# A change to a kernel

A Trainium2 kernel in raw Bass. Each change is traced through the code before it is run; then its result is given, and at the end why.

## The inputs

From the reference program:

~~~python
D_MODEL = 2048
BATCH = 1
SEQ = 256
DEPTH = 1
MEM_LEN = 256
LRU_WIDTH = 2048
LRU_BLOCKS = 16
LRU_BLOCK_DIM = LRU_WIDTH // LRU_BLOCKS
CONV_WIDTH = 4
LRU_C = 8.0
DIFF_HEADS = 8
DIFF_HEAD_DIM = 128
DIFF_V_DIM = 2 * DIFF_HEAD_DIM
DIFF_QK_WIDTH = DIFF_HEADS * 2 * DIFF_HEAD_DIM
DIFF_WIDTH = DIFF_HEADS * DIFF_V_DIM
ROT_DIM = DIFF_HEAD_DIM // 4
ROPE_THETA = 500000.0
Q_BLOCK = 128
MEM_HEADS = 4
MEM_HEAD_DIM = 384
MEM_WIDTH = MEM_HEADS * MEM_HEAD_DIM
N_BRANCHES = 3
PEER_HEADS = 8
N_KEYS = 128
N_EXPERTS = N_KEYS * N_KEYS
PEER_TOPK = 16
PEER_KEY_DIM = 256
PEER_SUBKEY_DIM = PEER_KEY_DIM // 2
PEER_TOKEN_BLOCK = 128
DEEPNORM_ALPHA = (2 * DEPTH) ** 0.25
DEEPNORM_BETA = (8 * DEPTH) ** -0.25
LN_EPS = 1e-5
IN_SPLITS = (LRU_WIDTH, LRU_WIDTH, DIFF_QK_WIDTH, DIFF_QK_WIDTH, DIFF_WIDTH, MEM_WIDTH, N_BRANCHES * D_MODEL)
IN_WIDTH = sum(IN_SPLITS)
kernel_name = "hybrid_rglru_diffattn_memxattn_peer"
~~~

The reference program's inputs, by name, type and shape:

~~~text
x: float32 [1, 256, 2048]
mem: float32 [1, 256, 2048]
positions: int32 [1, 256]
w_in: float32 [1, 2048, 17920]
b_gate: float32 [1, 6144]
conv_w: float32 [1, 4, 2048]
conv_b: float32 [1, 2048]
lru_w_a: float32 [1, 2, 16, 128, 128]
lru_b_a: float32 [1, 2, 2048]
lru_w_i: float32 [1, 2, 16, 128, 128]
lru_b_i: float32 [1, 2, 2048]
lru_lambda: float32 [1, 2, 2048]
diff_lambda: float32 [1, 4, 128]
diff_subln: float32 [1, 256]
w_mem_kv: float32 [1, 2048, 3072]
w_branch_lru: float32 [1, 2048, 2048]
w_branch_diff: float32 [1, 2048, 2048]
w_branch_mem: float32 [1, 1536, 2048]
w_out: float32 [1, 2048, 2048]
ln1_g: float32 [1, 2048]
ln1_b: float32 [1, 2048]
peer_w_q: float32 [1, 2048, 2048]
peer_sub_keys: float32 [1, 8, 2, 128, 128]
peer_u: float32 [1, 16384, 2048]
peer_v: float32 [1, 16384, 2048]
ln2_g: float32 [1, 2048]
ln2_b: float32 [1, 2048]
~~~

## The kernel

This version passes the check below. Parts that the changes do not touch are left out, as marked.

~~~python
import math
from contextlib import ExitStack
import concourse.bass as bass
from concourse import mybir
f32, f32r, bf16 = mybir.dt.float32, mybir.dt.float32r, mybir.dt.bfloat16
i32, u32 = mybir.dt.int32, mybir.dt.uint32
ALU = mybir.AluOpType
ACT = mybir.ActivationFunctionType
AX = mybir.AxisListType
ds = bass.ds
P = 128
D = 2048
TOK = 256
NT = TOK // P
KT = D // P
BLK = 128
WIDE = 512
KQ = 4
UNIT = KT * BLK
# ... lines 20 to 23 left out
MB = MEM_W // P
# ... lines 25 to 29 left out
LAM_INIT = 0.8 - 0.6 * math.exp(0.0)
# ... lines 31 to 33 left out
GROUPS, GC = 4, 32
GT = 8
GH = GT // 2
STEPS = TOK // GT
HALF0 = GC // 4
LOWEST = -3.0e38
# ... lines 40 to 46 stand in the diff
M_MEM = M_MQ + MB - 2
M_MK = M_MQ + MB + 2
M_MV = M_MK + MB
# ... lines 50 to 54 left out
M_WQ = M_OUT + D // WIDE * 4
M_EXP = M_WQ + 2 * PH
PAIRS = KT + MB + 2 * HEADS + PH
def layer(nc, x, mem, pos, w_in, b_gate, conv_w, conv_b, lru_w_a, lru_b_a, lru_w_i, lru_b_i, lru_lambda,
# ... lines 59 to 61 left out
    with ctx:
        def sb(name, shape, dt=f32, stack=ctx):
            return stack.enter_context(nc.sbuf_tensor(name, shape, dt))
        def sem(name):
            return ctx.enter_context(nc.semaphore(name))
        raw = [sb(f"raw{s}", [P, UNIT]) for s in range(2)]
# ... lines 68 to 70 left out
        ones1 = sb("ones1", [1, 1])
        vrow = sb("vrow", [P, 2, P])
        vec = sb("vec", [P, 2, P])
# ... lines 74 to 80 stand in the diff
        posi = sb("posi", [ROT, TOK], i32, S0)
        lp = sb("lp", [P, 4, P], f32, S0)
        S0.close()
        brh = sb("brh", [P, KT, TOK], f32r, A)
        brl = sb("brl", [P, KT, TOK], f32r, A)
        L = ExitStack()
# ... lines 87 to 100 left out
        M = ExitStack()
        mv = sb("mv", [P, 2, MEM_W], f32, M)
        mk = sb("mk", [P, MB, MEM], f32, M)
        M.close()
        S = ExitStack()
        qk = sb("qk", [P, 8, TOK], f32, S)
        vv = sb("vv", [P, 2, WIDE], f32, S)
        ex = sb("ex", [P, 2, 2, 2, TOK], f32, S)
        at = sb("at", [P, 2, 2, TOK], f32, S)
        S.close()
        sb("held_a", [P, 24, TOK], f32, A)
# ... lines 112 to 117 stand in the diff
        Z1.close()
        Z2 = ExitStack()
        brmh = sb("brmh", [P, MB, TOK], f32r, Z2)
        brml = sb("brml", [P, MB, TOK], f32r, Z2)
        Z4 = ExitStack()
# ... lines 123 to 125 left out
        Z4.close()
        rsh = sb("rsh", [ROT, 4, TOK], f32, Z2)
        Z2.close()
# ... lines 129 to 189 left out
        B1.close()
        B2 = ExitStack()
# ... lines 192 to 196 left out
        wh = [sb(f"wh{s}", [P, TOK], f32r, B2) for s in range(2)]
        wl = [sb(f"wl{s}", [P, TOK], f32r, B2) for s in range(2)]
        B2.close()
# ... lines 200 to 205 stand in the diff
        units_done = sem("units_done")
        turned = sem("turned")
        bank_read = [sem("bank_read0"), sem("bank_read1")]
# ... lines 209 to 240 stand in the diff
        dve_link, act_link = sem("dve_link"), sem("act_link")
        def settle(eng):
            eng.sem_inc(passed, 1)
        class Link:
            def __init__(self, eng, s):
                self.eng, self.sem, self.n, self.off = eng, s, 0, 0
            def __call__(self, ins):
                ins.then_inc(self.sem, 1)
                self.n += 1
                self.eng.wait_ge(self.sem, self.off + self.n)
            def mark(self, ins):
                ins.then_inc(self.sem, 1)
                self.n += 1
            def wait(self, n):
                self.eng.wait_ge(self.sem, self.off + n)
# ... lines 256 to 274 left out
        win_v, kv_v = rows(w_in[0]), rows(w_mem_kv[0])
# ... lines 276 to 278 left out
        k3 = lambda t: t[:, :].rearrange("p (k c) -> p k c", c=BLK)
        w3 = lambda t: t[:, :].rearrange("p (k c) -> p k c", c=WIDE)
        start_free = ((FREE, (lru_mm, mpv, br_made, merge_made, score, best_exp, w_lo, gates_read, tok_read,
                              mlo, olo, gate_read, act_one2, bank_read[0], bank_read[1])), (FREE2, (gate_mm, key_score, top_done)))
        block = ctx.enter_context(nc.Block())
        @block.sync
# ... lines 285 to 300 stand in the diff
                for s in range(2):
                    mq_col(2 * i + s, M_MQ + 2 * i + s, s)
            for t in range(NT):
                load(M_MEM + 2 * t, 0, raw[0][:, :], mem[0, t * P:(t + 1) * P, :])
                mq_col(MB - 2 + t, M_MEM + 2 * t + 1, 1)
            with sp_.Fori(0, MB // 2) as i:
                for s in range(2):
                    col(M_MK + 2 * i + s, s, kv_v, i * (2 * BLK) + s * BLK)
            with sp_.Fori(0, MEM_W // WIDE) as g:
                for j in range(4):
                    load(M_MV + 4 * g + j, j % 2, w3(raw[j % 2]), kv_v[:, j * KQ:(j + 1) * KQ, ds(MEM_W + g * WIDE, WIDE)])
# ... lines 312 to 340 left out
            sp_.wait_ge(w_ready, GROUPS * GC)
# ... lines 342 to 344 left out
            for t in range(NT):
                for half in range(2):
                    sp_.wait_ge(ln_done, 2 * NT + 2 * t + half + 1)
                    h = slice(half * D // 2, (half + 1) * D // 2)
                    sp_.dma_start(out[0, t * P:(t + 1) * P, h], res[:, t, h]).then_inc(out_done, 16)
            sp_.wait_ge(out_done, 16 * 2 * NT)
        @block.gpsimd
        def _(pool):
# ... lines 353 to 382 left out
            def lru_finish(q):
# ... lines 384 to 387 left out
                pool.tensor_tensor(hst[:, :, 0, :], hst[:, :, 0, :], gkept[:, :, :], ALU.mult).then_inc(br_made, 1)
                pool.wait_ge(br_hi, q + 1)
                pool.tensor_tensor(brl[:, ds(2 * q, 2), :], hst[:, :, 0, :], brh[:, ds(2 * q, 2), :].bitcast(f32),
                                   ALU.subtract).then_inc(summed, 1)
            def lru_square(q):
                pool.wait_ge(bank_read[1], 2 * q + 2 + FREE)
                pool.wait_ge(br_made, q + FREE)
# ... lines 395 to 457 left out
            pool.wait_ge(acc_read, 8 * (GROUPS - 1))
# ... lines 459 to 461 left out
        def _(act):
            link = Link(act, act_link)
# ... lines 464 to 470 stand in the diff
                    h = slice(q * HALF, min((q + 1) * HALF, kt * BLK))
                    act.activation(hi[d][:, h], raw[s][:, h], ACT.Copy).then_inc(hi_made, 2)
            def split_turned(m, s, j):
                for b in range(4):
                    if b % 2 == 0:
                        act.wait_ge(units_done, 2 * m - 3 + b // 2)
                    act.wait_ge(turned, j * 4 + (b + 1))
# ... lines 478 to 490 stand in the diff
                act.activation(vec[:, :, :].rearrange("p a b -> p (a b)")[:, 0:P + 98], psS[0][:, 0:P + 98], ACT.Copy).then_inc(set_act, 1)
                act.activation(ifc[:, :], psS[1][0:ROT, 0:1], ACT.Copy).then_inc(set_act, 1)
            def setup_exp():
                act.wait_ge(set_dve, 1)
                act.activation(spt[:, 1, :], spt[:, 0, :], ACT.Exp, scale=-1.0).then_inc(set_act, 1)
                act.activation(lame[:, :], lsum[:, :], ACT.Exp).then_inc(set_act, 1)
            def setup_sin():
                act.wait_ge(set_dve, 3)
                act.activation(sinT[:, :], rtmp[:, 2, :], ACT.Sin).then_inc(set_act, 1)
                act.activation(cosT[:, :], rtmp[:, 3, :], ACT.Sin).then_inc(set_act, 1)
# ... lines 501 to 528 left out
            def lru_out(q):
                act.wait_ge(br_made, q + 1 + FREE)
                act.activation(brh[:, ds(2 * q, 2), :], hst[:, :, 0, :], ACT.Copy).then_inc(br_hi, 1)
            def lru_round(r, stage=2):
# ... lines 533 to 536 left out
                if stage == 1:
                    act.wait_ge(set_dve, 2)
# ... lines 539 to 556 left out
            def take_block(m, dst, n, s, b):
                result(m, s)
                act.activation(dst[:, ds(n, 1), :].rearrange("p a t -> p (a t)"), psU[b][:, 0:TOK],
                               ACT.Copy).then_inc(bank_read[b], 1)
# ... lines 561 to 574 left out
            with act.Fori(2, MB // 2 - 2) as i:
                m = M_MQ + 2 * i
                for s in range(2):
                    split(m + 1 + s, 1 - s)
# ... lines 579 to 588 stand in the diff
            take_block(M_MEM + 3, mq, MB - 1, 1, 1)
            act.wait_ge(summed, KT)
            with act.Fori(0, MB // 2) as i:
# ... lines 592 to 598 left out
            def gate(m, col):
                result(m, 0)
                act.activation(gt[:, :], psU[0][:, 0:TOK], ACT.Sigmoid, bias=vec[:, 0, ds(col + 80, 1)]).then_inc(bank_read[0], 1)
            with act.Fori(0, MEM_HEADS) as h:
                for k in range(4):
                    m = M_MA + 8 * h + 2 * k
                    split(m + 1, 1)
                    act.wait_ge(merge_made, 4 * h + k + FREE)
# ... lines 607 to 614 left out
                    if k == 2:
                        act.wait_ge(mturned, h + 1)
                        act.activation(pmT[:, :, :].rearrange("p a t -> p (a t)"), psT[2][:, :], ACT.Copy).then_inc(mpT, 1)
                    if k == 3:
                        act.wait_ge(mpv, h + 1 + FREE)
                        for c in range(MC):
                            act.activation(brmh[:, ds(h * MC + c, 1), :].rearrange("p a t -> p (a t)"),
                                           psT[(0, 1, 3)[c]][:, 0:TOK], ACT.Copy).then_inc(mhi, 1)
            def softmax_exp(p, hh):
                act.wait_ge(smax, 2 * p + hh + 1)
# ... lines 625 to 629 left out
                last.then_inc(sexp, 1)
            def take_turned_attn(p, hh):
                act.wait_ge(aturned, 2 * p + hh + 1)
                act.activation(at[:, hh, :, :].rearrange("p a t -> p (a t)"), psS[hh][:, :], ACT.Copy).then_inc(atT, 1)
            def head_norm(p):
                for hh in range(2):
                    act.wait_ge(pv, 2 * p + hh + 1)
# ... lines 637 to 639 left out
                last.then_inc(sqsum, 1)
                act.wait_ge(srt, 2 * p + 1)
                act.activation(rstd[:, :], ssq[:, :], ACT.Sqrt).then_inc(sqsum, 1)
            def take_heads(p):
                for hh in range(2):
                    act.wait_ge(oturned, 2 * p + hh + 1)
                    for c in range(2):
                        act.activation(brh[:, ds(4 * p + 2 * hh + c, 1), :].rearrange("p a t -> p (a t)"),
                                       psS[hh][:, c * TOK:(c + 1) * TOK], ACT.Copy, scale=vec[:, 1, 98 + c:99 + c]).then_inc(ohi, 1)
            def attention(p, before=None):
                m = M_D + 12 * p
                for j in range(8):
                    split(m + j + 1, (j + 1) % 2)
                    if j == 0:
                        act.wait_ge(score, 2 * p + FREE)
# ... lines 655 to 661 left out
                    act.activation(qk[:, j, :], psU[j % 2][:, 0:TOK], ACT.Copy).then_inc(bank_read[j % 2], 1)
# ... lines 663 to 672 left out
            def merge(i, base_m, col, n0):
                m = base_m + 2 * i
                split(m + 1, 1, MB if n0 == 1 else KT)
                act.wait_ge(merge_made, n0 * KT + i + FREE)
                gate(m, i + col)
                split(m + 2, 0)
                if n0 == 2:
                    act.wait_ge(merge_made, n0 * KT + i + 1 + FREE)
                    act.activation(mh[:, ds(i, 1), :].rearrange("p a t -> p (a t)"),
                                   merged[:, ds(i, 1), :].rearrange("p a t -> p (a t)"), ACT.Copy).then_inc(mg_hi, 1)
# ... lines 683 to 703 left out
            def take_sub_keys():
                for b in range(4):
                    act.wait_ge(sub_turned, b + 1)
                    act.activation(skT[:, 4 * b:4 * b + 4, :].rearrange("p a n -> p (a n)"), psT[b][:, :], ACT.Copy).then_inc(sk_made, 1)
            norm_act(0, hbuf[:, 16:24, :].rearrange("p a b -> p (a b)"), take_sub_keys)
            for t in range(NT):
                for b in range(4):
                    act.wait_ge(x1_turned, 4 * t + b + 1)
                    act.activation(x1h[:, 4 * b:4 * b + 4, t * P:(t + 1) * P],
                                   psT[b][:, :].rearrange("p (k c) -> p k c", c=P), ACT.Copy).then_inc(x1_hi, 1)
            def query(h, m, j):
                act.wait_ge(key_score, 2 * h + j - 1 + FREE2)
                result(m + j, j)
                act.activation(qT[:, j, :], psU[j][:, 0:TOK], ACT.Copy).then_inc(bank_read[j], 1)
# ... lines 718 to 731 left out
            def split_w(m, s, n):
                act.wait_ge(w_ready, n + 1)
                act.wait_ge(units_done, 2 * m - 2)
                act.activation(wh[s][:, :], wt[:, :], ACT.Copy).then_inc(w_hi, 1)
# ... lines 736 to 748 left out
            for g in range(GROUPS):
                mu, mv_ = M_EXP + 2 * g * GC, M_EXP + (2 * g + 1) * GC
# ... lines 751 to 765 left out
                if g > 0:
                    act.wait_ge(w_ready, g * GC)
                    with act.Fori(0, GC // 2 - 1) as i:
                        pair(i)
                else:
# ... lines 771 to 773 left out
                    act.activation(pickT[:, 0:2, :].rearrange("p a t -> p (a t)"), psS[1][:, :], ACT.Copy).then_inc(pickT_made, 1)
                    act.activation(pickT[:, 2, :], psS[0][:, 0:TOK], ACT.Copy).then_inc(pickT_made, 1)
# ... lines 776 to 792 left out
        @block.vector
        def _(dve):
            link = Link(dve, dve_link)
# ... lines 796 to 817 stand in the diff
                dve.wait_ge(small_in, 9 * 16)
                dve.tensor_scalar(hb[:, :], vec[:, 1, 0:64], 0.5, None, ALU.mult)
                dve.scalar_tensor_tensor(spt[:, 0, :], vec[:, 1, 64:96], -1.0, vec[:, 1, 64:96], ALU.mult, ALU.max)
                link(dve.tensor_tensor(lp[:, 0:4:2, :], lp[:, 0:4:2, :], lp[:, 1:4:2, :], ALU.mult))
                dve.tensor_reduce(lsum[:, :], lp[:, 0:4:2, :], AX.X, ALU.add).then_inc(set_dve, 1)
            def setup_softplus():
                dve.wait_ge(set_act, 4)
# ... lines 825 to 839 left out
                dve.tensor_scalar(vec[:, 1, 98:100], vec[:, 1, 96:98], 1.0 - LAM_INIT, None, ALU.mult).then_inc(set_dve, 1)
            def setup_angles():
# ... lines 842 to 855 left out
                dve.tensor_scalar(cang, cang, math.pi / 2, None, ALU.add).then_inc(set_dve, 1)
            def conv(r, b, first=False):
                n = 2 * r + b
                x_, ax = xc[:, b, :], axp[:, b, :]
                dve.wait_ge(units_done, 2 * (M_LRU + 2 * n) + 2)
# ... lines 861 to 889 left out
            def lru_round(r, stage=2):
                m = M_LRU + 4 * r
                split(m + 1, 1)
                if stage == 0:
                    dve.wait_ge(set_act, 2)
# ... lines 895 to 915 left out
            dve.wait_ge(set_act, 6)
            dve.tensor_scalar(sinT[:, :], sinT[:, :], sgn[:, 0:1], None, ALU.mult).then_inc(set_dve, 1)
# ... lines 918 to 933 left out
            with dve.Fori(2, MB // 2 - 2) as i:
                for s in range(2):
# ... lines 936 to 942 stand in the diff
                for s in range(2):
                    split(M_MK + 2 * i + s + 1, 1 - s)
            dve.wait_ge(summed, KT)
            for g in range(MEM_W // WIDE):
                def take():
                    for t in range(2):
                        last = dve.tensor_copy(mv[:, t, g * WIDE:(g + 1) * WIDE], psT[g % 2 * 2 + t][:, :])
# ... lines 950 to 954 left out
            with link.loop(MEM_HEADS, 1) as h:
                for k in range(4):
# ... lines 957 to 974 left out
                    dve.tensor_tensor(merged[:, ds(4 * h + k, 1), :].rearrange("p a t -> p (a t)"), psU[1][:, 0:TOK],
                                      gt[:, :], ALU.mult).then_inc(merge_made, 1)
                    if k == 3:
                        for c in range(MC):
                            dve.wait_ge(mhi, MC * h + c + 1)
                            w = (slice(None), ds(h * MC + c, 1), slice(None))
                            dve.tensor_tensor(brml[w].rearrange("p a t -> p (a t)"), psT[(0, 1, 3)[c]][:, 0:TOK],
                                              brmh[w].rearrange("p a t -> p (a t)").bitcast(f32), ALU.subtract).then_inc(mlo, 1)
            def rotary(p, hh):
# ... lines 984 to 992 left out
                dve.tensor_tensor(rows4, rows4, rsh[:, :, :], ALU.add).then_inc(rotated, 1)
            def softmax_max(p, hh):
                dve.wait_ge(score, 2 * p + hh + 1 + FREE)
# ... lines 996 to 999 left out
                dve.tensor_scalar(nmx[:, 4 * hh:4 * hh + 4], mx[:, 4 * hh:4 * hh + 4], -QSCALE, None, ALU.mult).then_inc(smax, 1)
            def attn_weights(p, hh):
                dve.wait_ge(sexp, 2 * p + hh + 1)
# ... lines 1003 to 1014 left out
                last.then_inc(attn, 1)
            def head_norm(p):
                dve.wait_ge(sqsum, 2 * p + 1)
                dve.tensor_scalar(ssq[:, :], ssq[:, :], 1.0 / VD, EPS, ALU.mult, ALU.add).then_inc(srt, 1)
                dve.wait_ge(sqsum, 2 * p + 2)
                dve.reciprocal(rstd[:, :], rstd[:, :]).then_inc(srt, 1)
                dve.wait_ge(srt, 2 * p + 2)
                for hh in range(2):
# ... lines 1023 to 1025 left out
                    last.then_inc(onorm, 1)
            def take_heads(p):
                for hh in range(2):
                    dve.wait_ge(ohi, 4 * p + 2 * hh + 2)
                    for c in range(2):
                        w = (slice(None), ds(4 * p + 2 * hh + c, 1), slice(None))
                        dve.scalar_tensor_tensor(brl[w].rearrange("p a t -> p (a t)"), psS[hh][:, c * TOK:(c + 1) * TOK],
                                                 vec[:, 1, 98 + c:99 + c], brh[w].rearrange("p a t -> p (a t)").bitcast(f32),
                                                 ALU.mult, ALU.subtract).then_inc(olo, 1)
# ... lines 1035 to 1061 left out
            def merge(i, base_m, n0, between=lambda: None):
# ... lines 1063 to 1070 left out
                dve.tensor_tensor(mg, mg, pt[:, :], ALU.add).then_inc(merge_made, 1)
                if n0 == 2:
                    dve.wait_ge(mg_hi, i + 1)
                    w = (slice(None), ds(i, 1), slice(None))
                    dve.tensor_tensor(ml[w].rearrange("p a t -> p (a t)"), mg,
                                      mh[w].rearrange("p a t -> p (a t)").bitcast(f32), ALU.subtract).then_inc(mg_lo, 1)
# ... lines 1077 to 1094 left out
            class Norm:
# ... lines 1096 to 1098 left out
                def mean(self, t):
                    link(dve.tensor_reduce(mom[:, 0, t:t + 1], rowsum[:, t, :], AX.X, ALU.add))
                    dve.tensor_scalar(nmom[:, t:t + 1], mom[:, 0, t:t + 1], -1.0 / D, None, ALU.mult).then_inc(ln_mean, 1)
# ... lines 1102 to 1104 left out
                def variance(self, t):
                    dve.wait_ge(ln_act, 4 * self.k + 2 * t + 1)
                    dve.tensor_scalar(mom[:, 1, t:t + 1], mom[:, 1, t:t + 1], 1.0 / D, EPS, ALU.mult, ALU.add).then_inc(ln_dve, 1)
# ... lines 1108 to 1181 left out
            dve.wait_ge(top_done, 2 * PH + FREE2)
# ... lines 1183 to 1229 left out
            def weigh(m, s, c, n):
                dve.wait_ge(w_lo, n + FREE)
                cc = (slice(None), ds(c, 1), slice(None))
                dve.tensor_tensor(wt[:, :], hbuf[cc].rearrange("p a t -> p (a t)"), gbuf[cc].rearrange("p a t -> p (a t)"),
                                  ALU.mult).then_inc(w_ready, 1)
            def split_w(s, n):
                dve.wait_ge(w_hi, n + 1)
                dve.tensor_tensor(wl[s][:, :], wt[:, :], wh[s][:, :].bitcast(f32), ALU.subtract).then_inc(w_lo, 1)
            for g in range(GROUPS):
                mu, mv_ = M_EXP + 2 * g * GC, M_EXP + (2 * g + 1) * GC
# ... lines 1240 to 1307 left out
                for t in range(NT):
                    if t == 0:
                        dve.wait_ge(sum_made, g + 1)
                    else:
                        dve.wait_ge(units_done, 2 * (mv_ + GC))
                    for n in range(4):
                        w = (slice(None), t, slice(n * 512, (n + 1) * 512))
                        bank = ps[4 * t + n][:, :]
                        if g == 0:
                            dve.tensor_copy(acc[w], bank).then_inc(acc_read, 1)
                        elif g + 1 < GROUPS:
                            dve.tensor_tensor(acc[w], acc[w], bank, ALU.add).then_inc(acc_read, 1)
                        else:
# ... lines 1321 to 1324 left out
                            dve.scalar_tensor_tensor(res[w], bank, 1.0, acc[w], ALU.mult, ALU.add,
                                                     accum_out=rowsum[:, t, n:n + 1]).then_inc(acc_read, 1)
                    if g + 1 == GROUPS:
                        dve.wait_ge(acc_read, 8 * g + 4 * (t + 1))
# ... lines 1329 to 1332 left out
                dve.wait_ge(acc_read, 8 * (g + 1))
                if g + 1 < GROUPS:
                    split_turned(mv_ + GC, 0)
            norm.last_tile()
        @block.tensor
        def _(pe):
# ... lines 1339 to 1352 stand in the diff
                        one.then_inc(units_done, 2)
                    pe.matmul(o, w_h[:, k, :], al[:, k, :], start=False, stop=False)
# ... lines 1355 to 1357 left out
            def wide(m, ah, al, reads, after=lambda j: None, b=0):
                for j in range(4):
# ... lines 1360 to 1366 stand in the diff
                            for k in (2 * half, 2 * half + 1):
                                a_h = ah[:, KQ * j + k, t * P:(t + 1) * P]
                                a_l = al[:, KQ * j + k, t * P:(t + 1) * P]
                                o = psT[b + t][:, :]
                                pe.matmul(o, a_h, w_h[:, k, :], start=j == 0 and k == 0, stop=False)
                                pe.matmul(o, a_h, w_l[:, k, :], start=False, stop=False)
# ... lines 1373 to 1384 stand in the diff
                pe.transpose(psS[0][:, 0:P], vrow[:, 0, :], ident[:, :])
# ... lines 1386 to 1394 stand in the diff
                pe.wait_ge(gates_read, r + FREE)
                for d in range(2):
                    for k in range(2):
                        last = pe.matmul(psT[2 * b + d][:, k * TOK:(k + 1) * TOK], lru_w[:, k, d, :], xc[:, b, :], start=True, stop=True)
                last.then_inc(lru_mm, 1)
            def lru_round(r, first=False):
                for b in range(2):
                    m = M_LRU + 4 * r + 2 * b
                    read = 0 if first else 2 * r + b - 1
                    if first and b == 1:
                        pe.wait_ge(set_act, 2)
                    unit(m, 0, 6 * b, xh, xl, KT, read)
                    if first and b == 0:
                        turn_vectors()
                    unit(m + 1, 1, 6 * b + 1, xh, xl, KT, read, mid=lambda: lru_products(r, b), mid_at=3 * KT // 4)
# ... lines 1410 to 1412 left out
            with pe.Fori(0, MB // 2 - 2) as i:
                for s in range(2):
# ... lines 1415 to 1424 stand in the diff
                    unit(M_MK + 2 * i + s, s, s, memh, meml, KT, KT + MB // 2 + i)
            for g in range(MEM_W // WIDE):
                wide(M_MV + 4 * g, memh, meml, max(g - 1, 0), b=g % 2 * 2)
# ... lines 1428 to 1431 left out
            with pe.Fori(0, MEM_HEADS) as h:
                for k in range(4):
                    m = M_MA + 8 * h + 2 * k
                    unit(m, 0, 0, xh, xl, KT, rd + 4 * h + k)
# ... lines 1436 to 1460 left out
            pe.wait_ge(merge_made, KT + FREE)
            pe.wait_ge(mlo, MC * MEM_HEADS + FREE)
            def scores(p, hh):
                pe.wait_ge(rotated, 2 * p + hh + 1)
                if hh == 0:
                    pe.wait_ge(olo, 4 * p + FREE)
# ... lines 1467 to 1470 left out
                last.then_inc(score, 1)
            def turn_attn(p, hh):
                pe.wait_ge(attn, 2 * p + hh + 1)
# ... lines 1474 to 1476 left out
                last.then_inc(aturned, 1)
            def values(p):
                pe.wait_ge(tok_read, MEM_W // WIDE + p + 1 + FREE)
                for hh in range(2):
                    pe.wait_ge(atT, 2 * p + hh + 1)
# ... lines 1482 to 1485 left out
                    last.then_inc(pv, 1)
            def turn_heads(p):
                for hh in range(2):
                    pe.wait_ge(onorm, 2 * p + hh + 1)
# ... lines 1490 to 1492 left out
                    last.then_inc(oturned, 1)
            def attention(p, before=None):
                m = M_D + 12 * p
                for j in range(8):
                    unit(m + j, j % 2, j % 2, xh, xl, KT, rd - merges * (j % 2) + 4 * p + j // 2,
                         mid=(lambda: scores(p, 0)) if j == 6 else lambda: None)
# ... lines 1499 to 1519 left out
            pe.wait_ge(olo, 2 * HEADS + FREE)
# ... lines 1521 to 1525 left out
            pe.wait_ge(merge_made, merges + FREE)
            pe.wait_ge(mg_lo, KT)
# ... lines 1528 to 1532 left out
            pe.wait_ge(tok_read, MEM_W // WIDE + HEADS // 2 + D // WIDE + FREE)
            keys_raw = gbuf[:, 0:8, :].rearrange("p a b -> p (a b)")
            for b in range(4):
                for q in range(4):
                    last = turn(keys_raw[:, (4 * b + q) * P:(4 * b + q + 1) * P], b, q)
                last.then_inc(sub_turned, 1)
            for t in range(NT):
                for b in range(4):
# ... lines 1541 to 1544 left out
                        pe.wait_ge(x1_lo, b + 1)
                    for q in range(4):
                        last = turn(res[:, t, (4 * b + q) * P:(4 * b + q + 1) * P], b, q)
# ... lines 1548 to 1558 stand in the diff
            def score_keys(h, j):
                pe.wait_ge(top_done, 2 * h + j - 1 + FREE2)
                pe.wait_ge(bank_read[j], rd - merges * j + h + 1 + FREE)
# ... lines 1562 to 1564 left out
                last.then_inc(key_score, 1)
            def queries(h, before=None, after=lambda: None):
                m = M_WQ + 2 * h
                unit(m, 0, 0, x1h, x1l, KT, rd + h, mid=lambda: before is not None and score_keys(before, 1))
# ... lines 1569 to 1576 left out
            for g in range(GROUPS):
                mu, mv_ = M_EXP + 2 * g * GC, M_EXP + (2 * g + 1) * GC
# ... lines 1579 to 1588 left out
                def gate_step(step, b, made, made2):
                    pe.wait_ge(made, made2)
# ... lines 1591 to 1606 left out
                if g == 0:
# ... lines 1608 to 1610 left out
                    for k in range(3):
                        dst = psS[1] if k < 2 else psS[0]
# ... lines 1613 to 1617 left out
                    with pe.Fori(HALF0, GC // 2 - 1) as i:
                        pair(i, mid=first_step(0), extra=first_step(1))
                    pair(GC // 2 - 1, last=True, mid=first_step(0), extra=first_step(1))
                else:
                    with pe.Fori(0, GC // 2 - 1) as i:
                        pair(i, mid=one_step)
                    pair(GC // 2 - 1, last=True, mid=one_step)
                def v_products(s, t, half, first=False, final=False):
                    for part, (w, v) in enumerate(((wh[s], hi[s]), (wh[s], lo[s]), (wl[s], hi[s]))):
                        for c in (2 * half, 2 * half + 1):
                            last = pe.matmul(ps[4 * t + c][:, :], w[:, t * P:(t + 1) * P], v[:, c * 512:(c + 1) * 512],
                                             start=first and part == 0, stop=final and part == 2)
# ... lines 1630 to 1636 stand in the diff
                            last = v_products(s, t, half, first)
                        last.then_inc(units_done, 1)
                pe.wait_ge(gate_read, (g + 1) * STEPS + FREE)
                pe.wait_ge(bank_read[0], r0 + GC // 2 + FREE)
                pe.wait_ge(bank_read[1], r0 - merges + GC // 2 + FREE)
                v_unit(mv_, 0, g * GC, first=True)
                v_unit(mv_ + 1, 1, g * GC + 1)
                with pe.Fori(1, GC // 2 - 1) as i:
                    for s in range(2):
                        v_unit(mv_ + 2 * i + s, s, g * GC + 2 * i + s)
                for t in range(NT):
# ... lines 1648 to 1654 stand in the diff
                            last.then_inc(units_done, 2)
                    if t == 0:
                        last.then_inc(sum_made, 1)
                if g + 1 < GROUPS:
                    turn_unit(mv_ + GC, 0, first=True, taken=lambda b: pe.wait_ge(acc_read, 8 * g + (3, 4, 5, 6)[b]))
                    pe.wait_ge(acc_read, 8 * (g + 1))
# ... lines 1661 to 1678 left out
~~~

## The check

Each version is built for the chip and then run in the instruction-level simulator with its race detector on. The run must end, and the outputs must be finite and agree with the reference within bounds. A version can fail by a data race, a semaphore race, a deadlock, NaN or inf, wrong values, a read of memory that it has not written, or a refusal by the build. The simulator fills memory that was never written with NaN and refuses most reads of bytes that still belong to an earlier tile.

## Change 1, to the kernel above

~~~diff
--- before.py
+++ after.py
@@ -40,7 +40,6 @@
 FREE, FREE2 = 1, 2
 COL_GATE, COL_AX, COL_Q, COL_K, COL_V = 0, 2048, 4096, 6144, 8192
 COL_MQ, COL_G = 10240, 11776
-PRE = 2
 TURNS = 4
 M_LRU = 0
 M_MQ = M_LRU + 2 * KT
@@ -74,7 +73,6 @@
         mom = sb("mom", [P, 4, 2])
         nmom = sb("nmom", [P, 2])
         rowsum = sb("rowsum", [P, NT, 4])
-        base = ExitStack()
         A = ExitStack()
         S0 = ExitStack()
         rtmp = sb("rtmp", [ROT, 4, TOK], f32, S0)
@@ -112,6 +110,9 @@
         mq = sb("mq", [P, MB, TOK], f32, A)
         xh = sb("xh", [P, KT, TOK], f32r, A)
         xl = sb("xl", [P, KT, TOK], f32r, A)
+        Z0 = ExitStack()
+        xrow = sb("xrow", [P, NT, D], f32, Z0)
+        Z0.close()
         Z1 = ExitStack()
         memh = sb("memh", [P, KT, MEM], f32r, Z1)
         meml = sb("meml", [P, KT, MEM], f32r, Z1)
@@ -200,6 +201,7 @@
         B.close()
         ps = [ctx.enter_context(nc.psum_tensor(f"ps{b}", [P, 512], f32)) for b in range(8)]
         psU, psT, psS = ps[0:2], ps[2:6], ps[6:8]
+        x_in, x_hi, x_lo = sem("x_in"), sem("x_hi"), sem("x_lo")
         raw_in = [sem("raw_in0"), sem("raw_in1")]
         hi_made = sem("hi_made")
         lo_made = sem("lo_made")
@@ -209,32 +211,32 @@
         tok_read = sem("tok_read")
         consts = sem("consts")
         small_in = sem("small_in")
-        vec_turned, vec_ready, set_dve, set_act = sem("vec_turned"), sem("vec_ready"), sem("set_dve"), sem("set_act")
+        vec_turned, set_dve, set_act = sem("vec_turned"), sem("set_dve"), sem("set_act")
         lru_in, lru_mm, gates_read, xc_kept, in_made = (sem(n) for n in ("lru_in", "lru_mm", "gates_read", "xc_kept", "in_made"))
         exponents, gelu_kept = sem("exponents"), sem("gelu_kept")
         dec_squared, scanned, summed = sem("dec_squared"), sem("scanned"), sem("summed")
         xc_made, decays, w_made, root_made = sem("xc_made"), sem("decays"), sem("w_made"), sem("root_made")
-        br_made, br_hi, br_lo = sem("br_made"), sem("br_hi"), sem("br_lo")
+        br_made, br_hi = sem("br_made"), sem("br_hi")
         kv_made = sem("kv_made")
         staged = sem("staged")
         mscore, mmax, mexp, mprob, mturned, mpT, mpv, mhi, mlo = (sem("mem_" + n) for n in (
             "score", "max", "exp", "prob", "turned", "probT", "pv", "hi", "lo"))
-        gate_made, merge_made, mg_hi, mg_lo = sem("gate_made"), sem("merge_made"), sem("mg_hi"), sem("mg_lo")
-        qk_made, rotated, score, smax, sexp, attn, aturned, atT, pv, sqsum, onorm, oturned, ohi, olo, srt = (
-            sem("d_" + n) for n in ("qk", "rotated", "score", "max", "exp", "attn", "turned", "attnT", "pv",
+        merge_made, mg_hi, mg_lo = sem("merge_made"), sem("mg_hi"), sem("mg_lo")
+        rotated, score, smax, sexp, attn, aturned, atT, pv, sqsum, onorm, oturned, ohi, olo, srt = (
+            sem("d_" + n) for n in ("rotated", "score", "max", "exp", "attn", "turned", "attnT", "pv",
                                     "sqsum", "onorm", "oturned", "hi", "lo", "root"))
         res_in, sub_in, ln1_in, ln2_in = sem("res_in"), sem("sub_in"), sem("ln1_in"), sem("ln2_in")
         ln_mean, ln_dve, ln_act, ln_done = sem("ln_mean"), sem("ln_dve"), sem("ln_act"), sem("ln_done")
         x1_hi, x1_lo, sub_turned, sk_made = sem("x1_hi"), sem("x1_lo"), sem("sub_turned"), sem("sk_made")
         x1_turned = sem("x1_turned")
-        q_made, key_score, top_done = sem("q_made"), sem("key_score"), sem("top_done")
+        key_score, top_done = sem("key_score"), sem("top_done")
         best_made, best_exp, pick_made, pick_turned, pickT_made = (
             sem(n) for n in ("best_made", "best_exp", "pick_made", "pick_turned", "pickT_made"))
         hit_made, hit_keys = sem("hit_made"), sem("hit_keys")
         neg_staged, dist_made, act_one2 = sem("neg_staged"), sem("dist_made"), sem("act_one2")
         i2_staged, one2_made, one1_made, gate_mm, gate_read = (
             sem(n) for n in ("i2_staged", "one2_made", "one1_made", "gate_mm", "gate_read"))
-        h_made, w_ready, w_hi, w_lo, acc_read = sem("h_made"), sem("w_ready"), sem("w_hi"), sem("w_lo"), sem("acc_read")
+        w_ready, w_hi, w_lo, acc_read = sem("w_ready"), sem("w_hi"), sem("w_lo"), sem("acc_read")
         sum_made, res_scaled, res_added = sem("sum_made"), sem("res_scaled"), sem("res_added")
         out_done = sem("out_done")
         passed = sem("passed")
@@ -285,16 +287,19 @@
         def _(sp_):
             def load(m, s, dst, src, first=False):
                 if not first:
-                    sp_.wait_ge(lo_made, (m + (PRE - 1)) * 4)
+                    sp_.wait_ge(lo_made, (m - 1) * 4)
                     settle(sp_)
                 sp_.dma_start(dst, src).then_inc(raw_in[s], 16)
             for t in range(NT):
-                load(t - PRE, t, raw[t][:, :], x[0, t * P:(t + 1) * P, :], first=True)
-            def col(m, s, view, c):
-                load(m, s, k3(raw[s]), view[:, :, ds(c, BLK)])
-            with sp_.Fori(0, KT) as i:
-                col(M_LRU + 2 * i, 0, win_v, COL_AX + i * BLK)
-                col(M_LRU + 2 * i + 1, 1, win_v, COL_GATE + i * BLK)
+                sp_.dma_start(xrow[:, t, :], x[0, t * P:(t + 1) * P, :]).then_inc(x_in, 16)
+            def col(m, s, view, c, first=False):
+                load(m, s, k3(raw[s]), view[:, :, ds(c, BLK)], first)
+            def lru_cols(i, first=False):
+                col(M_LRU + 2 * i, 0, win_v, COL_AX + i * BLK, first)
+                col(M_LRU + 2 * i + 1, 1, win_v, COL_GATE + i * BLK, first)
+            lru_cols(0, first=True)
+            with sp_.Fori(1, KT) as i:
+                lru_cols(i)
             def mq_col(n, m, s):
                 col(m, s, win_v, COL_MQ + n * BLK)
             with sp_.Fori(0, MB // 2 - 1) as i:
@@ -464,7 +469,7 @@
             def split(m, s, kt=KT, free=True, into=None, after=None):
                 d = s if into is None else into
                 u = m - 2 if after is None else after
-                act.wait_ge(raw_in[s], (m + PRE - s) * 8 + 16)
+                act.wait_ge(raw_in[s], (m - s) * 8 + 16)
                 for q in range(2):
                     if free:
                         act.wait_ge(units_done, 2 * u + 1 + q)
@@ -478,13 +483,13 @@
                     act.activation(hi[s][:, b * 512:(b + 1) * 512], psT[b][:, :], ACT.Copy).then_inc(hi_made, 1)
             def result(m, b):
                 act.wait_ge(units_done, 2 * m + 2)
-            def take_rows(r, m, dst, t):
+            def take_rows(r, dst, t, made):
                 for b in range(4):
                     act.wait_ge(turned, 4 * r + b + 1)
                     act.activation(dst[:, 4 * b:4 * b + 4, t * P:(t + 1) * P],
-                                   psT[b][:, :].rearrange("p (k c) -> p k c", c=P), ACT.Copy).then_inc(hi_made, 1)
+                                   psT[b][:, :].rearrange("p (k c) -> p k c", c=P), ACT.Copy).then_inc(made, 1)
             for t in range(NT):
-                take_rows(t, t - PRE, xh, t)
+                take_rows(t, xh, t, x_hi)
             split(0, 0, free=False)
             def setup_vectors():
                 act.wait_ge(vec_turned, 1)
@@ -579,10 +584,10 @@
                     take_block(m + s, mq, 2 * i + s, s, s)
             split(M_MEM - 1, 1)
             take_block(M_MEM - 2, mq, MB - 4, 0, 0)
-            take_rows(2, M_MEM, memh, 0)
+            take_rows(2, memh, 0, hi_made)
             split(M_MEM + 1, 1, into=0, after=M_MEM - 2)
             take_block(M_MEM - 1, mq, MB - 3, 1, 1)
-            take_rows(3, M_MEM + 2, memh, 1)
+            take_rows(3, memh, 1, hi_made)
             split(M_MEM + 3, 1, after=M_MEM - 1)
             take_block(M_MEM + 1, mq, MB - 2, 1, 0)
             split(M_MK, 0, after=M_MEM + 1)
@@ -796,22 +801,22 @@
             def split(m, s, kt=KT, into=None):
                 d = s if into is None else into
                 for q in range(2):
-                    dve.wait_ge(hi_made, (m + PRE) * 4 + 2 * (q + 1))
+                    dve.wait_ge(hi_made, m * 4 + 2 * (q + 1))
                     h = slice(q * HALF, min((q + 1) * HALF, kt * BLK))
                     dve.tensor_tensor(lo[d][:, h], raw[s][:, h], hi[d][:, h].bitcast(f32), ALU.subtract).then_inc(lo_made, 2)
             def split_turned(m, s):
                 for b in range(4):
-                    dve.wait_ge(hi_made, (m + PRE) * 4 + (b + 1))
+                    dve.wait_ge(hi_made, m * 4 + (b + 1))
                     h = slice(b * 512, (b + 1) * 512)
                     dve.tensor_tensor(lo[s][:, h], psT[b][:, :], hi[s][:, h].bitcast(f32), ALU.subtract).then_inc(lo_made, 1)
-            def split_rows(m, hi_, lo_, t):
+            def split_rows(hi_, lo_, t, made, before, done):
                 for b in range(4):
-                    dve.wait_ge(hi_made, (m + PRE) * 4 + b + 1)
+                    dve.wait_ge(made, before + b + 1)
                     w = (slice(None), slice(4 * b, 4 * b + 4), slice(t * P, (t + 1) * P))
                     dve.tensor_tensor(lo_[w], psT[b][:, :].rearrange("p (k c) -> p k c", c=P), hi_[w].bitcast(f32),
-                                      ALU.subtract).then_inc(lo_made, 1)
+                                      ALU.subtract).then_inc(done, 1)
             for t in range(NT):
-                split_rows(t - PRE, xh, xl, t)
+                split_rows(xh, xl, t, x_hi, 4 * t, x_lo)
             split(0, 0)
             def setup_sums():
                 dve.wait_ge(set_act, 2)
@@ -936,7 +941,7 @@
                     split(M_MQ + 2 * i + s + 1, 1 - s)
             split(M_MEM - 1, 1)
             for t in range(NT):
-                split_rows(M_MEM + 2 * t, memh, meml, t)
+                split_rows(memh, meml, t, hi_made, (M_MEM + 2 * t) * 4, lo_made)
                 split(M_MEM + 2 * t + 1, 1, into=t)
             split(M_MK, 0)
             with dve.Fori(0, MB // 2) as i:
@@ -1339,14 +1344,14 @@
             def turn(src, bank, q, identity=ident):
                 return pe.transpose(psT[bank][:, q * P:(q + 1) * P], src, identity[:, :])
             def unit(m, s, b, ah, al, kt, reads, taken=None, mid=lambda: None, mid_at=KT // 2, mem_before=False):
-                pe.wait_ge(lo_made, (m + PRE) * 4 + 2)
+                pe.wait_ge(lo_made, m * 4 + 2)
                 pe.wait_ge(taken or bank_read[b % 2], reads + FREE)
                 w_h, w_l = k3(hi[s]), k3(lo[s])
                 for k in range(kt):
                     if k == mid_at:
                         mid()
                     if k == KT // 2:
-                        pe.wait_ge(lo_made, (m + PRE) * 4 + 4)
+                        pe.wait_ge(lo_made, m * 4 + 4)
                     o = ps[b][:, 0:TOK]
                     one = pe.matmul(o, w_h[:, k, :], ah[:, k, :], start=k == 0, stop=False)
                     if mem_before and k == 0:
@@ -1360,7 +1365,7 @@
                     s = j % 2
                     w_h, w_l = w3(hi[s]), w3(lo[s])
                     for half in range(2):
-                        pe.wait_ge(lo_made, (m + j + PRE) * 4 + 2 * (half + 1))
+                        pe.wait_ge(lo_made, (m + j) * 4 + 2 * (half + 1))
                         if j == 0 and half == 0:
                             pe.wait_ge(tok_read, reads + FREE)
                         for t in range(2):
@@ -1373,12 +1378,11 @@
                                 last = pe.matmul(o, a_l, w_h[:, k, :], start=False, stop=j == 3 and k == KQ - 1)
                         last.then_inc(units_done, 1)
                     after(j)
-            def turn_rows(m, s, ready):
-                pe.wait_ge(raw_in[s], (m + PRE - s) * 8 + 16)
+            def turn_rows(rows_, ready):
                 for b in range(4):
                     ready(b)
                     for q in range(4):
-                        last = turn(raw[s][:, (4 * b + q) * P:(4 * b + q + 1) * P], b, q)
+                        last = turn(rows_[:, (4 * b + q) * P:(4 * b + q + 1) * P], b, q)
                     last.then_inc(turned, 1)
             def turn_vectors():
                 pe.wait_ge(small_in, 9 * 16)
@@ -1386,9 +1390,11 @@
                 pe.transpose(psS[0][:, P:P + 98], vrow[0:98, 1, :], ident[0:98, 0:98])
                 pe.matmul(psS[1][0:ROT, 0:1], ifr[0:1, :], ones1[0:1, 0:1], start=True, stop=True).then_inc(vec_turned, 1)
             pe.wait_ge(consts, 6 + HALF_ROT)
-            turn_rows(-PRE, 0, lambda b: None)
-            turn_rows(1 - PRE, 1, lambda b: pe.wait_ge(lo_made, b + 1))
-            pe.wait_ge(lo_made, 8)
+            pe.wait_ge(x_in, 16)
+            turn_rows(xrow[:, 0, :], lambda b: None)
+            pe.wait_ge(x_in, 32)
+            turn_rows(xrow[:, 1, :], lambda b: pe.wait_ge(x_lo, b + 1))
+            pe.wait_ge(x_lo, 8)
             def lru_products(r, b):
                 pe.wait_ge(xc_made, 2 * r + b + 1)
                 pe.wait_ge(lru_in, (2 * r + b + 1) * 32)
@@ -1415,10 +1421,14 @@
                     unit(M_MQ + 2 * i + s, s, s, xh, xl, KT, KT + i)
             unit(M_MEM - 2, 0, 0, xh, xl, KT, KT + MB // 2 - 2)
             pe.wait_ge(gates_read, KT // 2 + FREE)
-            turn_rows(M_MEM, 0, lambda b: None)
+            pe.wait_ge(raw_in[0], M_MEM * 8 + 16)
+            turn_rows(raw[0], lambda b: None)
+            def turn_second_mem():
+                pe.wait_ge(raw_in[0], (M_MEM + 2) * 8 + 16)
+                turn_rows(raw[0], lambda b: pe.wait_ge(lo_made, M_MEM * 4 + b + 1))
             unit(M_MEM - 1, 1, 1, xh, xl, KT, KT + MB // 2 - 2)
             unit(M_MEM + 1, 0, 0, xh, xl, KT, KT + MB // 2 - 1, mem_before=True,
-                 mid=lambda: turn_rows(M_MEM + 2, 0, lambda b: pe.wait_ge(lo_made, (M_MEM + PRE) * 4 + b + 1)))
+                 mid=turn_second_mem)
             unit(M_MEM + 3, 1, 1, xh, xl, KT, KT + MB // 2 - 1, mem_before=True)
             with pe.Fori(0, MB // 2) as i:
                 for s in range(2):
@@ -1548,11 +1558,11 @@
                     last.then_inc(x1_turned, 1)
             pe.wait_ge(x1_lo, 4 * NT)
             def turn_unit(m, s, first=False, taken=lambda b: None):
-                pe.wait_ge(raw_in[s], (m + PRE - s) * 8 + 16)
+                pe.wait_ge(raw_in[s], (m - s) * 8 + 16)
                 for b in range(4):
                     taken(b)
                     if not first:
-                        pe.wait_ge(lo_made, (m + PRE - 1) * 4 + (b + 1))
+                        pe.wait_ge(lo_made, (m - 1) * 4 + (b + 1))
                     for q in range(4):
                         last = turn(raw[s][:, (4 * b + q) * P:(4 * b + q + 1) * P], b, q)
                     last.then_inc(turned, 1)
@@ -1630,7 +1640,7 @@
                     return last
                 def v_unit(m, s, n, first=False):
                     for half in range(2):
-                        pe.wait_ge(lo_made, (m + PRE) * 4 + 2 * (half + 1))
+                        pe.wait_ge(lo_made, m * 4 + 2 * (half + 1))
                         if half == 0:
                             pe.wait_ge(w_lo, n + 1 + FREE)
                         for t in range(NT):
@@ -1648,7 +1658,7 @@
                     for s in range(2):
                         for half in range(2):
                             if t == 0:
-                                pe.wait_ge(lo_made, (mv_ + GC - 2 + s + PRE) * 4 + 2 * (half + 1))
+                                pe.wait_ge(lo_made, (mv_ + GC - 2 + s) * 4 + 2 * (half + 1))
                                 pe.wait_ge(w_lo, g * GC + GC - 1 + s + FREE)
                             last = v_products(s, t, half, final=s == 1)
                         if t == 1:
~~~

### Trace

1. The hunks in order.
- Constants: `PRE` is removed.
- `base` ExitStack is removed.
- `Z0`/`xrow` [P, 2, 2048] f32 is added on stack `A`, closed before `Z1`.
- Semaphores: `x_in`, `x_hi`, `x_lo` are added; `vec_ready`, `br_lo`, `gate_made`, `qk_made`, `q_made`, `h_made` are dropped.
- Sync: `load` waits `(m - 1) * 4`; x goes to `xrow` on `x_in`; the first two column loads take no wait.
- Act: `split` raw_in threshold; `take_rows` gets a semaphore argument; calls for xh (`x_hi`) and memh (`hi_made`).
- Vector: `split`, `split_turned`, `split_rows` thresholds; x rows count on `x_lo`.
- Tensor: `unit`, `wide`, `turn_rows`, `turn_unit`, `v_unit` and the final v thresholds; x turns from `xrow`; memory turns get explicit raw_in waits.

2. Space and placement of `xrow`. 2 * 2048 * 4 = 16 KiB per partition. `Z1` then opens at the same address with `memh` and `meml`, 16 * 256 * 4 = 16 KiB each, so the peak is not raised by `xrow`. Does a write to `memh` come while `xrow` is still read? The first is `take_rows(2, memh, 0, hi_made)`, which waits `turned >= 9`. `turned` counts 4 per `turn_rows`; 9 needs both x calls (8) and one increment of the memory call, all attached to PE transposes. The reads are finished; closed. Tensors in lines 123 to 125 and 129 to 189 may share the bytes; their lines are not shown.

3. Raw slot counts. Formerly each slot began with one x load. Now m=0, s=0 waits `(0 - 0) * 8 + 16 = 16`, and m=1, s=1 waits 16: the first load of each. m=2 waits 32, the second load of slot 0. With M_MQ = 32 and MB = 12, M_MEM = 42: slot 0 has had m = 0, 2, ..., 42, that is 22 loads, 352; the wait is 42*8+16 = 352. M_MEM+2 = 44 waits 368. These agree. In each slot the next load follows a lo_made wait that depends on the earlier load, so raw_in never has two DMAs in flight.

4. Load permission. `load(2)` waits `lo_made >= 4`, which is unit 0 split by DVE. Middle trip i=8: m=16 waits 60, that is units 0 to 14 split. Last, m=31 waits 120: units 0 to 29. Right for a two-slot ring. m=0 and m=1 have no previous occupant in raw, because x no longer passes through it. `settle` is skipped there; a wait on `passed`, if any, lies in unseen lines.

5. hi/lo counts. `split` adds 2+2 to `hi_made` and DVE adds 2+2 to `lo_made`. DVE `split(0, 0)` waits 2 then 4; `unit(0)` waits `lo_made` 2 then 4. The x rows are off these counters. The memory rows stay on them: DVE `before = 42 * 4 = 168`, waits 169 to 172, and `take_rows(2...)` raises 168 to 172. The second has before 176, after unit 43 has added 4. `turn_second_mem` waits `lo_made` 169 to 172, the DVE reads of psT banks 0 to 3 by the first memory rows. Consistent. `v_unit` and `turn_unit` shift by the same 8.

6. x path on psT. `turn_rows(xrow[:, 1, :], ...)` waits `x_lo >= b+1` before rewriting bank b. `x_lo` is incremented by DVE after reading psT[b], and DVE waited `x_hi`, incremented by Act after its read of psT[b]. Thus both readers are done. The final `x_lo >= 8` precedes the first `unit`, so all of xh and xl are written before matmul reads them. DVE for t=1 waits `x_hi` 5 to 8. The PSUM order holds.

7. Operands of the new reads. `turn(rows_[:, ...], b, q)` takes `xrow[:, t, :]` as an f32 [P, 128] slice in SBUF and the same identity. `raw[0]` is passed as a handle and indexed by `rows_[:, slice]`, as before. The DMA is f32 to f32 on the SP queue, so no cast arises. These are legal.

8. The arrival of x. The lines are
`sp_.dma_start(xrow[:, t, :], x[0, t * P:(t + 1) * P, :]).then_inc(x_in, 16)` for t = 0 and 1, with nothing between them. PE does `pe.wait_ge(x_in, 16)`, turns `xrow[:, 0, :]`, then `pe.wait_ge(x_in, 32)`. Can the first wait be met by the second DMA? Before the change x rows had separate semaphores, `raw_in[0]` and `raw_in[1]`. Now both transfers are in flight on one semaphore. The Trainium skill (DMA: Bandwidth & Descriptors) says a DMA's increment of 16 is made by up to 16 engines finishing independently, that completion is not FIFO per issuing queue, and that two DMAs sharing a semaphore can let a wait pass before the first has landed. For instance 12 engines done with t=0 and 4 of them done with t=1 gives 16, while four engines' rows of t=0 are missing. No other wait on PE orders t=0: `consts` covers constants only. The suspicion stands.

9. Could another line close it? The wait for 32 comes after the four banks of t=0 are already transposed, so it protects only t=1. Sync issues further loads to raw with no wait on `x_in`. Nothing closes the 16 threshold. `small_in` by contrast is waited at its full `9 * 16`, so a shared semaphore is safe there.

10. Dropped names. Printed lines use none of `PRE`, `vec_ready`, `br_lo`, `gate_made`, `qk_made`, `q_made`, `h_made`, `base` after the change; unseen lines cannot be judged.

11. Weighing. Thresholds, the memh overlay and the PSUM banks all close. The one open fault is the wait `x_in >= 16`, which increments of either of two unordered DMAs can meet; it exists on every run as a semaphore race and is the first PE wait after the constants. The data consequence, reading unlanded xrow, is only possible by timing, so it ranks behind. The forecast is a semaphore race, with a pass remaining if the checker takes the two same-queue DMAs as ordered.

Verdict before the run: it fails with a semaphore race (chance of passing: 22 in 100).

### Result

The version failed with a semaphore race.

~~~text
SemaphoreRace: PE (I-6910) waits for semaphore $100 x_in >= 16, which can be met by SP (I-52) (incremented it to 16) and also by SP (I-53) (incremented it to 32): on hardware the wait may pass after either.
~~~

## Trying a fix

Step 8 of the trace found this fault: SP's I-52 and I-53 are the two `xrow` loads on $100 `x_in`, and PE's I-6910 is the wait for 16. One semaphore per row gives each wait a single DMA to count.

~~~diff
--- before.py
+++ after.py
@@ -202,5 +202,5 @@
         ps = [ctx.enter_context(nc.psum_tensor(f"ps{b}", [P, 512], f32)) for b in range(8)]
         psU, psT, psS = ps[0:2], ps[2:6], ps[6:8]
-        x_in, x_hi, x_lo = sem("x_in"), sem("x_hi"), sem("x_lo")
+        x_in, x_hi, x_lo = [sem("x_in0"), sem("x_in1")], sem("x_hi"), sem("x_lo")
         raw_in = [sem("raw_in0"), sem("raw_in1")]
         hi_made = sem("hi_made")
@@ -292,5 +292,5 @@
                 sp_.dma_start(dst, src).then_inc(raw_in[s], 16)
             for t in range(NT):
-                sp_.dma_start(xrow[:, t, :], x[0, t * P:(t + 1) * P, :]).then_inc(x_in, 16)
+                sp_.dma_start(xrow[:, t, :], x[0, t * P:(t + 1) * P, :]).then_inc(x_in[t], 16)
             def col(m, s, view, c, first=False):
                 load(m, s, k3(raw[s]), view[:, :, ds(c, BLK)], first)
@@ -1391,7 +1391,7 @@
                 pe.matmul(psS[1][0:ROT, 0:1], ifr[0:1, :], ones1[0:1, 0:1], start=True, stop=True).then_inc(vec_turned, 1)
             pe.wait_ge(consts, 6 + HALF_ROT)
-            pe.wait_ge(x_in, 16)
+            pe.wait_ge(x_in[0], 16)
             turn_rows(xrow[:, 0, :], lambda b: None)
-            pe.wait_ge(x_in, 32)
+            pe.wait_ge(x_in[1], 16)
             turn_rows(xrow[:, 1, :], lambda b: pe.wait_ge(x_lo, b + 1))
             pe.wait_ge(x_lo, 8)
~~~

Each `x_in[t]` is raised by one DMA only, from 0 to 16, so each PE wait stands for its own row tile. One semaphore is added where the change had dropped six names and added three, so the total stays below the old one. The column loads keep one transfer in flight per `raw_in` semaphore. What remains is a fault hidden behind the first, likely in left-out lines that share bytes with `xrow`. Chance of passing: 88 in 100.

The patched version passed the check.

The pass confirms that with `x_in[0]` and `x_in[1]` the check finds no race and no second fault in this build; the patched version was not run on a chip. The patch cures the fault: one DMA alone can meet each wait for 16. It keeps `xrow`, both transfers in flight and the early turn of row tile 0, and costs one more semaphore. The forecast's "likely in left-out lines" was a guess, and no such fault showed.

## Why change 1 failed

For a wait for at least a count on a semaphore that DMAs share, a DMA's increment that it did not count is safe only when ordered after the wait, or after the increments that the wait counted. The second x load is ordered after neither. The message states the race, and the page that step 8 names gives its ground in the hardware.

Before the change the rows counted on `raw_in[0]` and `raw_in[1]`. Later loads of a raw slot share its semaphore safely, because `load` first waits on `lo_made`, which depends on the earlier load having been consumed.

On a chip. The wait can pass with part of row block 0 not landed, so PE could transpose stale bytes into `psT`, from which Act and DVE make `xh` and `xl`. That harm is not run.

The trace in hindsight. Step 8 decided it, with a case of 12 plus 4 engine completions that adds up to 16.

The recounts in steps 3 and 5 hold: 22 loads give 352 and 42*8+16 = 352; the memory rows start at 42*4 = 168 and 44*4 = 176. One detail is false: step 1 puts `xrow` on stack `A`, but the code passes `Z0`, a stack of its own that is closed before `Z1`; step 2's placement does not suffer from it.

Step 9's remark that `small_in` is waited "at its full `9 * 16`" rests on increments that are left out. Steps 2 and 10 leave placement and dropped names to unseen lines. The patched version, which differs only in `x_in`, settles the doubts of steps 2 and 10 for the simulator's check.

To carry over. When DMAs share a semaphore, check whether two can be in flight on it while a wait asks for less than their total. If so, give each its own semaphore, wait for the total before the first use, or issue the later DMA only after that wait or after the increments that it counts.
